# A change to a kernel

A Trainium2 kernel in raw Bass. Each change is traced through the code before it is run; then its result is given, and at the end why.

## The inputs

From the reference program:

~~~python
D_MODEL = 1024
BATCH = 1
SEQ = 1024
DEPTH = 1
CTX_LEN = 256
GRID_W = 64
D_MIX = D_MODEL
W_A = D_MIX // 4
W_B = D_MIX // 4
W_C = D_MIX // 4
W_D = D_MIX - W_A - W_B - W_C
MLSTM_HEADS = 4
MLSTM_HD = W_A // MLSTM_HEADS
MLSTM_CHUNK = 64
SGU_GROUPS = 4
SGU_GD = W_B // SGU_GROUPS
SGU_CHUNK = 128
CONV_WIDTH = 31
CONV_PAD = CONV_WIDTH // 2
S5_P = 16
S5_GROUPS = W_D // S5_P
S5_N = 64
D_FF = -(-8 * D_MODEL // (3 * 256)) * 256
ALPHA = (2 * DEPTH) ** 0.25
BETA = (8 * DEPTH) ** -0.25
LN_EPS = 1e-5
OFF_B = 4 * W_A + 4 * MLSTM_HEADS
OFF_C = OFF_B + 2 * W_B
OFF_D = OFF_C + 2 * W_C
P_IN = OFF_D + W_D
_first_inputs = first_inputs
_narrow_inputs = first_inputs
EPS = 1e-6
CONV_WIDTH_2 = 4
MIX_WIDTH = 2 * D_MODEL
ATT_HEAD_DIM = 64
ATT_WIDTH = MIX_WIDTH // 4
ATT_HEADS = ATT_WIDTH // ATT_HEAD_DIM
Q_BLOCK = 128
SSD_HEAD_DIM = 64
SSD_WIDTH = MIX_WIDTH // 2
SSD_HEADS = SSD_WIDTH // SSD_HEAD_DIM
SSD_GROUPS = 2
SSD_STATE = 128
SSD_CHUNK = 128
DT_MIN = 0.001
def setup_inputs(seed=0):
    out = dict(first_inputs(seed))
    for name, value in second_inputs(seed + 1).items():
        if name != "x":
            out[name + "_2"] = value
    return out
def setup_inputs(seed=0):
    import zlib
    import numpy as np
    out = dict(_drawn_inputs(seed))
    spreads = {}
    factors = {'s5_glu_b': 8.0,
     'norm_g_2': 6.458,
     'q_norm_g_2': 8.0,
     'k_norm_g_2': 8.0,
     'forget_b_2': 8.0,
     'ssd_conv_b_2': 64.0,
     'ssd_dt_bias_2': 2.919,
     'ssd_d_2': 200.0,
     'ssd_norm_g_2': 47.361,
     'lru_conv_b_2': 8.0,
     'lru_w_a_2': 6.585,
     'lru_b_a_2': 200.0,
     'lru_w_x_2': 3.319,
     'lru_b_x_2': 64.0}
    for name, (base, spread) in spreads.items():
        noise = np.random.default_rng([zlib.crc32(name.encode()), seed]).standard_normal(out[name].shape)
        drawn = base * np.exp(spread * noise) if base else spread * noise
        out[name] = jnp.asarray(drawn.astype(out[name].dtype))
    for name, factor in factors.items():
        out[name] = (out[name] * factor).astype(out[name].dtype)
    return out
~~~

## The kernel

This version passes the check below. Parts that the changes do not touch are left out, as marked.

~~~python
import math
from contextlib import ExitStack, contextmanager
import concourse.bass as bass
from concourse import mybir
P = 128
F32 = mybir.dt.float32
ALU = mybir.AluOpType
ACT = mybir.ActivationFunctionType
AX = mybir.AxisListType.X
PSB = 512
D = 1024
KT = D // P
T = 1024
NT = T // P
HALF = 512
TC = 256
NTC = TC // P
W_MIX = D // 4
HEADS, HD = 4, 64
O_Q, O_K, O_V, O_O, O_G = 0, W_MIX, 2 * W_MIX, 3 * W_MIX, 4 * W_MIX
O_B = O_G + 4 * HEADS
O_C = O_B + 2 * W_MIX
O_D = O_C + 2 * W_MIX
P_IN = O_D + W_MIX
CONV_W, CONV_PAD, GRID = 31, 15, 64
ROWS = T // GRID
S5G, S5P, S5N = 16, 16, 64
# ... lines 28 to 31 left out
FT = D_FF // P
ALPHA = 2.0 ** 0.25
# ... lines 34 to 52 left out
class Named:
    def __init__(self, by_name):
        self.by_name = by_name
    def __getattr__(self, name):
        return self.by_name[name]
class Arena:
    def __init__(self, tensor, size):
        self.t, self.size = tensor, size
# ... lines 61 to 76 left out
COL = {}
# ... lines 78 to 80 left out
        COL[_name] = (_at, _n)
# ... lines 82 to 92 left out
BASE = 2048
assert M_SMALL + 300 < BASE
TILE8 = KT * T
X0 = BASE
H0 = X0 + TILE8
C0 = H0 + TILE8
Z0 = C0 + KT * TC
Z_TILES = 12
KC0 = Z0 + Z_TILES * T
# ... lines 102 to 107 left out
WR0 = U5C0 + 2048
# ... lines 109 to 111 left out
def clear_if_used_up(nc, n):
    if used_semaphores[0] + n > N_SEMAPHORES:
        free = sorted(nc.released_uncleared_semaphores)
        with nc.Block() as block:
            @block.gpsimd
            def _(pool):
                first = free[0]
                for a, b in zip(free, free[1:] + [None]):
                    if b != a + 1:
                        pool.sem_clear(range(first, a + 1))
                        first = b
        used_semaphores[0] = 0
def semaphores(nc, S, ctx, prefix, names):
    n = len(names.split())
    if S.group is None:
        clear_if_used_up(nc, n)
    used_semaphores[0] += n
    return Named({n: ctx.enter_context(nc.semaphore(f"{prefix}_{n}")) for n in names.split()})
@contextmanager
def memory(S):
    if S.group is None:
        with ExitStack() as ctx:
            yield ctx
    else:
        yield S.group[0]
@contextmanager
def block_of(nc, S):
    if S.group is None:
        with nc.Block() as block:
            yield block
    else:
        yield S.group[1]
def beside(n_semaphores, *stages):
# ... lines 145 to 153 left out
                S.group = None
    return run
def psum(nc, ctx, name, *shape):
    return ctx.enter_context(nc.psum_tensor(name, [P, *shape], F32))
# ... lines 158 to 177 stand in the diff
                n = 0
                for p, pack in enumerate(PACKS):
                    at = 0
                    for name, k in pack:
# ... lines 182 to 186 left out
                        else:
                            flat = {1: "a -> a", 2: "a b -> (a b)", 3: "a b c -> (a b c)"}[len(a.shape)]
                            v = (a.rearrange(flat) if len(a.shape) > 1 else a).rearrange("(r q) -> r q", q=P)
                            sp.dma_start(rows[at:at + k, p, :], v).then_inc(s.rows, 16)
                            n += 1
                        at += k
                S.n_rows = n
                sp.dma_start(xtok, I["x"].rearrange("b (i p) d -> p (b i) d", p=P)).then_inc(s.xin, 16)
# ... lines 195 to 209 stand in the diff
                for m in (S.ones, S.t_le, S.t_ge, S.t_lt, S.t_gt):
                    pool.memset(m, 1.0).then_inc(s.memset, 1)
                pool.memset(S.mean, 1.0 / D).then_inc(s.memset, 1)
                pool.wait_ge(s.memset, 7)
                pool.affine_select(out=S.ident, in_=S.ident, compare_op=ALU.not_equal, fill=1.0, base=0,
                                   pattern=[[-1, P]], channel_multiplier=1).then_inc(s.masks, 1)
                for m, sign, op in ((S.t_le, 1, ALU.is_ge), (S.t_ge, -1, ALU.is_ge),
                                    (S.t_lt, 1, ALU.is_gt), (S.t_gt, -1, ALU.is_gt)):
                    pool.affine_select(out=m, in_=m, compare_op=op, fill=0.0, base=0, pattern=[[sign, P]],
                                       channel_multiplier=-sign).then_inc(s.masks, 1)
            @block.tensor
            def _(pe):
                pe.wait_ge(s.masks, 5)
                pe.wait_ge(s.rows, 16 * S.n_rows)
# ... lines 224 to 252 stand in the diff
                dve.wait_ge(s.dve, 1)
                for half in (slice(0, 64), slice(64, 128)):
                    nc.vector.memset(S.blk[half, half], 1.0 / 64)
                at = 0
                for p, pack in enumerate(PACKS):
                    k = sum(n for _, n in pack)
                    dve.wait_ge(s.turned, p + 1)
# ... lines 260 to 304 stand in the diff
    with memory(S) as ctx:
# ... lines 306 to 312 stand in the diff
                for j in range(4):
                    sp.dma_start(slots[j], weights(j)).then_inc(loaded[j], 16)
                if irregular:
                    for m in range(4, n_tiles):
                        sp.wait_ge(s.done, halves * (m - 3))
                        sp.dma_start(slots[m % 4], weights(m)).then_inc(loaded[m % 4], 16)
# ... lines 319 to 324 left out
            def _(pe):
                with pe.Fori(0, n_tiles // 4) as i:
                    for j in range(4):
                        pe.wait_ge(loaded[j], i * 16 + 16)
# ... lines 329 to 351 stand in the diff
                    copy_out(nc.scalar, act)
            else:
                @block.vector
                def _(dve):
                    copy_out(nc.vector, dve)
class Chain:
    def __init__(self, engine, sem):
        self.engine, self.sem, self.n = engine, sem, 0
    def __call__(self, ins):
        ins.then_inc(self.sem, 1)
        self.n += 1
        self.engine.wait_ge(self.sem, self.n)
def stage_project_1(nc, I, S):
    w = I["w_in"].rearrange("l (k p) n -> p (l k) n", p=P)
    first = [O_Q, O_Q + P, O_K, O_K + P, O_O, O_O + P, O_B, O_B + P] + [O_C + i * P for i in range(4)]
    funcs = [ACT.Copy] * 4 + [ACT.Sigmoid] * 2 + [ACT.Gelu_apprx_tanh] * 2 + [ACT.Copy] * 2 + [ACT.Sigmoid] * 2
# ... lines 368 to 374 stand in the diff
    wt = A.view(WR0, KT, n_tok)
    wd = A.view(WR0 + KT * n_tok, KT, W_MIX)
    wk = A.view(WR0 + KT * (n_tok + W_MIX), KT, W_MIX)
    w = I["w_in"].rearrange("l (k p) n -> p (l k) n", p=P)
    jobs = []
    for i in range(NT):
        tok = slice(i * P, (i + 1) * P)
        jobs.append((lambda k, tok=tok: S.hT[:, k, tok], lambda k: wt[:, k, 0:272], P, 272, "vg", i))
        jobs.append((lambda k, tok=tok: S.hT[:, k, tok], lambda k: wt[:, k, 272:528], P, 256, "sv", i))
    for i in range(NTC):
        tok = slice(i * P, (i + 1) * P)
        jobs.append((lambda k, tok=tok: S.ctxT[:, k, tok], lambda k: wt[:, k, 0:272], P, 272, "vg", NT + i))
    for j in range(S5L):
        jobs.append((lambda k, j=j: S.hT[:, k, j::S5L], lambda k: wd[:, k, :], P, 256, "s5", j))
    for j in range(S5L):
        jobs.append((lambda k, j=j: S.ctxT[:, k, j::S5L], lambda k: wd[:, k, :], S5CC, 256, "s5c", j))
# ... lines 391 to 407 stand in the diff
                for a, b, off, n in ((0, 256, O_V, 256), (256, 272, O_G, 16), (272, 528, O_B + W_MIX, 256)):
                    sp.dma_start(wt[:, :, a:b], w[:, :, off:off + n]).then_inc(s.wt, 16)
                sp.dma_start(wd, w[:, :, O_D:O_D + W_MIX]).then_inc(s.wd, 16)
                sp.dma_start(wk, w[:, :, O_K:O_K + W_MIX]).then_inc(s.wk, 16)
            @block.tensor
            def _(pe):
                pe.wait_ge(s.wt, 48)
                for n, (sta, mov, rows, cols, kind, _) in enumerate(jobs):
                    if n == 2 * NT + NTC:
# ... lines 417 to 454 stand in the diff
        cut = [slice(0, HALF), slice(HALF, T)]
# ... lines 456 to 461 stand in the diff
                            mm = pe.matmul(ps[:, h, :], S.ones, src(k)[:, cut[h]], start=(k == 0),
                                           stop=(k == n_tiles - 1))
                        mm.then_inc(s.sums, 1)
                for h in range(2):
                    pe.wait_ge(s.squared, n_tiles * (h + 1))
# ... lines 467 to 471 left out
            def _(dve):
# ... lines 473 to 479 left out
                for h in range(2):
                    dve.wait_ge(s.var, h + 1)
                    nc.vector.tensor_scalar(rs[:, cut[h]], ps[:, 2 + h, :], 1.0 / count, eps, ALU.mult, ALU.add)\
                        .then_inc(s.root, 1)
# ... lines 484 to 489 stand in the diff
            @block.scalar
            def _(act):
                for h in range(2):
                    for k in range(n_tiles):
                        if center:
# ... lines 495 to 497 left out
                for h in range(2):
                    act.wait_ge(s.root, h + 1)
                    nc.scalar.activation(rs[:, cut[h]], rs[:, cut[h]], ACT.Sqrt).then_inc(s.inverse, 1)
                for h in range(2):
                    for k in range(n_tiles):
# ... lines 503 to 513 stand in the diff
                nc.vector.memset(pad[:, :, 0:CONV_PAD], 0.0).then_inc(s.pads, 1)
                nc.vector.memset(pad[:, :, CONV_PAD + GRID:], 0.0).then_inc(s.pads, 1)
                for c in range(2):
                    nc.vector.tensor_tensor(pad[:, c * ROWS:(c + 1) * ROWS, CONV_PAD:CONV_PAD + GRID],
                                            S.z[:, 8 + c, :].rearrange("p (r t) -> p r t", r=ROWS),
# ... lines 519 to 521 left out
                for w in range(CONV_W):
                    for c in range(2):
                        src = pad[:, c * ROWS:(c + 1) * ROWS, w:w + GRID]
# ... lines 525 to 528 left out
                        else:
                            dve.wait_ge(s.taps, 2 * (w - 1) + c + 1)
                            nc.vector.scalar_tensor_tensor(out=a, in0=src, scalar=col(S, "conv_w", 2 * w + c),
                                                           in1=a, op0=ALU.mult, op1=ALU.add).then_inc(s.taps, 1)
    def final(act, k, h, cut):
# ... lines 534 to 540 stand in the diff
    ws = A.view(WR0, G, P)
    wsT = A.view(WR0 + 512, G, P)
    bs = A.view(WR0 + 1024, G, P)
    lnw = A.view(WR0 + 1536, W_MIX)
    lnb = A.view(WR0 + 1792, W_MIX)
    st = A.view(WR0 + 2048, NT, 6)
    mv = A.view(WR0 + 2100, NT, 2)
    rs = A.view(WR0 + 2120, NT)
# ... lines 549 to 554 left out
            def _(sp):
                sp.dma_start(ws, I["sgu_w"].rearrange("l g t s -> t (l g) s")).then_inc(s.ws, 16)
                sp.dma_start(bs[0:1, :, :], I["sgu_b"]).then_inc(s.rows, 16)
                sp.dma_start(lnw, I["sgu_ln_w"].broadcast_to([P, W_MIX])).then_inc(s.rows, 16)
                sp.dma_start(lnb, I["sgu_ln_b"].broadcast_to([P, W_MIX])).then_inc(s.rows, 16)
# ... lines 560 to 588 left out
            def _(act):
                act.wait_ge(s.root, 1)
                nc.scalar.activation(rs, rs, ACT.Sqrt).then_inc(s.root, 1)
# ... lines 592 to 620 left out
def stage_mlstm_gates(nc, I, S):
    A = S.arena
    N = NT + NTC
# ... lines 624 to 627 left out
    rows = A.view(C0, N * P)[0:8, :]
    first = A.view(WR0 + 500, 1)[0:8, :]
    with memory(S) as ctx:
# ... lines 631 to 633 left out
        pm = psum(nc, ctx, "mg_m", PSB)
# ... lines 635 to 637 left out
            def _(sp):
                sp.dma_start(bias, I["mlstm_gate_bias"].broadcast_to([P, 16])).then_inc(s.bias, 16)
# ... lines 640 to 679 left out
            def _(act):
                act.wait_ge(s.act, 1)
                nc.scalar.activation(e, e, ACT.Exp).then_inc(s.exped, 1)
                act.wait_ge(s.exped, 1)
                nc.scalar.activation(ln, e, ACT.Ln, bias=1.0).then_inc(s.exped, 1)
                act.wait_ge(s.act, 2)
                nc.scalar.activation(S.expn, S.expn, ACT.Exp, scale=-1.0)
# ... lines 687 to 710 left out
def stage_mlstm(nc, I, S):
    A = S.arena
    N = NT + NTC
# ... lines 714 to 724 left out
    with memory(S) as ctx:
# ... lines 726 to 729 left out
        with block_of(nc, S) as block:
            @block.tensor
            def _(pe):
# ... lines 733 to 755 left out
                for t, (h, o, i) in enumerate(tiles):
                    if t + 1 < len(tiles):
                        scores(t + 1)
                    for d in range(2):
# ... lines 760 to 763 left out
                        for j in range(a // P, b // P):
                            last = j if d == 0 else NT - 1
# ... lines 766 to 799 left out
            def _(dve):
# ... lines 801 to 805 left out
                def divide(h):
                    for d in range(2):
# ... lines 808 to 817 left out
                        else:
                            tmp = S.htmp.rearrange("p c j d -> p (c j) d")
# ... lines 820 to 841 left out
def stage_mlstm_out(nc, I, S):
    A = S.arena
    h = S.htok
    NH = NT * HEADS
# ... lines 846 to 848 left out
    rs = A.view(WR0 + 4200, NH)
    with memory(S) as ctx:
        s = semaphores(nc, S, ctx, "mo", "dve root turned out")
        ps = psum(nc, ctx, "mo_ps", 4, PSB)
# ... lines 853 to 873 left out
            def _(act):
                act.wait_ge(s.root, 1)
                nc.scalar.activation(rs, rs, ACT.Sqrt).then_inc(s.root, 1)
# ... lines 877 to 899 left out
def s5_views(S):
    A = S.arena
    V = Views()
    DT = 2 * KT
    z = Z0 + 6 * T
    V.ca = [A.view(z + i * DT * 9 * S5P, DT, 9 * S5P) for i in range(2)]
# ... lines 906 to 917 left out
    V.T = [A.view(H0, S5G, P), A.view(C0, S5G, P)]
# ... lines 919 to 924 left out
def stage_s5_params(nc, I, S):
    V = s5_views(S)
    A = S.arena
    DT = 2 * KT
    ld, dt, are, aim, x, y, k1, k2, mag, cs, sn, a1, n1, q_re, q_im, w1, w2, w3, u_re, u_im, v_re, v_im, r8, w4 = V.p
    S.s5_r8, S.s5_u = r8, (u_re, u_im)
# ... lines 931 to 1116 left out
def stage_s5(nc, I, S):
    V = s5_views(S)
    A = S.arena
    DT = 2 * KT
# ... lines 1121 to 1176 left out
            def _(act):
                for b in range(4):
                    act.wait_ge(s.out, b + 1)
                    g0 = 8 * (b // 2) + b % 2
                    nc.scalar.activation(
                        V.yc.rearrange("c j (g p) -> c g j p", g=S5G)[:, g0:g0 + 7:2, :, :],
                        po[:, b, :].rearrange("c (g j p) -> c g j p", g=4, j=S5L),
                        ACT.Gelu_apprx_tanh).then_inc(s.gelu, 1)
# ... lines 1185 to 1241 left out
    A = S.arena
# ... lines 1243 to 1246 left out
        ps = psum(nc, ctx, "s7_ps", 4, PSB)
        with block_of(nc, S) as block:
            @block.sync
            def _(sp):
                sp.dma_start(gw, I["s5_glu_w"].rearrange("l (k p) n -> p (l k) n", p=P)).then_inc(s.w, 16)
# ... lines 1252 to 1261 left out
            def _(act):
                for n in range(4):
                    m, h = n // 2, n % 2
                    act.wait_ge(s.done, n + 1)
                    nc.scalar.activation(sig[:, m, h * HALF:(h + 1) * HALF], ps[:, n, :], ACT.Sigmoid,
                                         bias=col(S, "s5_glu_b", m)).then_inc(s.sig, 1)
            @block.vector
            def _(dve):
                for m in range(2):
                    dve.wait_ge(s.sig, 2 * m + 2)
                    nc.vector.tensor_tensor(S.yT[:, 6 + m, :], V.ys[:, m, :], sig[:, m, :], ALU.mult)
# ... lines 1273 to 1277 left out
            def _(sp):
                sp.dma_start(dst, src).then_inc(s.copied, 16)
                sp.wait_ge(s.copied, 16)
# ... lines 1281 to 1287 left out
    def evac(dve, bank, m, h):
        cut = slice(h * HALF, (h + 1) * HALF)
        return dve.scalar_tensor_tensor(out=r[:, m, cut], in0=bank, scalar=S.mod[:, m + 16, 0:1],
                                        in1=S.xT[:, m, cut], op0=ALU.mult, op1=ALU.add)
# ... lines 1292 to 1298 left out
    tmp = S.arena.view(Z0 + TILE8, KT, T)
    rs = S.arena.view(Z0 + 2 * TILE8, T)
# ... lines 1301 to 1305 left out
        ring = Z0 + FT * T
        slots = [S.arena.view(ring + i * KT * P, KT, P) for i in range(4)]
        tmp = [S.arena.view(ring + 4 * KT * P + i * HALF, HALF) for i in range(4)]
        loaded = [s.w0, s.w1, s.w2, s.w3]
        ps = psum(nc, ctx, "f1_ps", 8, PSB)
# ... lines 1311 to 1338 left out
            def _(act):
                with act.Fori(0, FT // 2) as i:
                    for n in range(4):
                        act.wait_ge(s.done, i * 4 + (n + 1))
                        act.wait_ge(s.free, i * 4 + (n + 1))
                        nc.scalar.activation(tmp[n], ps[:, 2 * n, :], ACT.Silu).then_inc(s.silu, 1)
            @block.vector
            def _(dve):
                dve.sem_inc(s.free, 4)
                with dve.Fori(0, FT // 2) as i:
                    for n in range(4):
                        dve.wait_ge(s.silu, i * 4 + (n + 1))
                        nc.vector.tensor_tensor(S.hid[:, i * 2 + n // 2, (n % 2) * HALF:(n % 2 + 1) * HALF],
                                                tmp[n], ps[:, 2 * n + 1, :], ALU.mult).then_inc(s.free, 1)
# ... lines 1353 to 1357 left out
        slots = [S.arena.view(Z0 + FT * T + i * FT * P, FT, P) for i in range(2)]
        loaded = [s.w0, s.w1]
        ps = psum(nc, ctx, "f2_ps", 8, PSB)
        with block_of(nc, S) as block:
            @block.sync
            def _(sp):
                for j in range(2):
                    sp.dma_start(slots[j], w[:, :, bass.ts(j, P)]).then_inc(loaded[j], 16)
                with sp.Fori(1, KT // 2) as i:
                    for j in range(2):
                        sp.wait_ge(s.done, i * 4 + (2 * j - 2))
                        sp.dma_start(slots[j], w[:, :, bass.ts(i * 2 + j, P)]).then_inc(loaded[j], 16)
# ... lines 1370 to 1395 left out
    tmp = S.arena.view(Z0, KT, T)
    rs = S.arena.view(Z0 + TILE8, T)
# ... lines 1398 to 1409 left out
    tmp = S.arena.view(Z0, KT, T)
    rs = S.arena.view(Z0 + TILE8, T)
# ... lines 1412 to 1423 left out
        ps = psum(nc, ctx, f"{name}_ps", 8, PSB)
        views = []
        for _, n in parts:
            views.append(S.arena.view(at, KT, n))
            at += KT * n
        jobs = [(i, q) for i in range(NT) for q in range(len(parts))]
        with block_of(nc, S) as block:
            @block.sync
            def _(sp):
                for (off, n), v in zip(parts, views):
                    sp.dma_start(v, w[:, :, off:off + n]).then_inc(s.w, 16)
# ... lines 1435 to 1445 left out
            def _(act):
                for n, (i, q) in enumerate(jobs):
                    act.wait_ge(s.done, n + 1)
                    evac(nc.scalar, ps[:, n % 8, 0:parts[q][1]], i, q).then_inc(s.free, 1)
# ... lines 1450 to 1453 left out
    def evac(act, bank, i, q):
        out = (v[:, i, :], fd[:, i, 0:ATT_H], fd[:, i, ATT_H:])[q]
        return act.activation(out, bank, ACT.Copy)
    project_tokens(nc, S, "pv", w, [(V_OFF, ATT_W), (F_OFF, ATT_H), (DT_OFF, SSD_H)], FX0, evac)
def stage_att_norm(nc, I, S):
    A = S.arena
# ... lines 1460 to 1462 left out
    rs = A.view(FX0 + 2 * T, 2, T)
# ... lines 1464 to 1468 left out
        pm = psum(nc, ctx, "an_m", 4, PSB)
# ... lines 1470 to 1473 left out
            def _(sp):
                sp.dma_start(fb, I["forget_b_2"].broadcast_to([P, ATT_H])).then_inc(s.bias, 16)
# ... lines 1476 to 1536 left out
    A = S.arena
# ... lines 1538 to 1540 left out
    cb = A.view(FX0, 2, T)
# ... lines 1542 to 1551 left out
        s = semaphores(nc, S, ctx, "at", "rows rowsc masked scores logits m exped turned copied pv out inv")
# ... lines 1553 to 1680 left out
        ps = psum(nc, ctx, "ao_ps", 8, PSB)
        with block_of(nc, S) as block:
            @block.tensor
            def _(pe):
                for n in range(8):
                    m, half = n // 2, n % 2
                    for i in range(4):
                        t = pe.transpose(ps[:, n, i * P:(i + 1) * P], y[:, 4 * half + i, m * P:(m + 1) * P], S.ident)
                    t.then_inc(s.turned, 1)
            @block.vector
            def _(dve):
                for n in range(8):
                    m, cut = n // 2, slice((n % 2) * HALF, (n % 2 + 1) * HALF)
                    dve.wait_ge(s.turned, n + 1)
                    nc.vector.tensor_tensor(mix[:, m, cut], ps[:, n, :], za[:, m, cut], ALU.mult)
def dense_conv(nc, S, name, weights, n_tiles, taps, bias, out, ring_at, pad_at):
    pads = [S.arena.view(pad_at + j * (T + 4), T + 4) for j in range(4)]
    with memory(S) as ctx:
        s = semaphores(nc, S, ctx, name, "w0 w1 w2 w3 bank_free done copied conv taps zero")
        slots = [S.arena.view(ring_at + i * KT * P, KT, P) for i in range(4)]
        loaded = [s.w0, s.w1, s.w2, s.w3]
        ps = psum(nc, ctx, f"{name}_ps", 8, PSB)
# ... lines 1703 to 1753 left out
    at, _ = COL[name]
    return lambda m, w: S.cols[:, bass.ds(m + (at + w * n_tiles), 1)]
def stage_lru(nc, I, S):
    A = S.arena
    w = I["w_in_2"].rearrange("l (k p) n -> p (l k) n", p=P)
    at = QK0
# ... lines 1760 to 1762 left out
    ring = FX0 + 4 * T
    bd = A.view(FX0 + 4 * T, 8, P)
    bat, _ = COL["lru_conv_b_2"]
# ... lines 1766 to 1773 left out
        ps = psum(nc, ctx, "lr_ps", 8, PSB)
        with block_of(nc, S) as block:
            @block.sync
            def _(sp):
                sp.wait_ge(s.zero, 1)
                for n, name in enumerate(("lru_w_a_2", "lru_w_x_2")):
                    for e2 in range(2):
                        sp.dma_start(bd[64 * e2:64 * e2 + 64, 4 * n:4 * n + 4, 64 * e2:64 * e2 + 64],
                                     I[name].rearrange("l (t e) d o -> e d (l t) o", e=2)[e2]).then_inc(s.bd, 16)
# ... lines 1783 to 1849 left out
    A = S.arena
    src, dst = A.view(FD0, 192), A.view(FE0, 192)
# ... lines 1852 to 1856 left out
            def _(dve):
                nc.vector.tensor_copy(dst, src).then_inc(s.moved, 1)
def stage_project_ssd(nc, I, S):
    A = S.arena
    w = I["w_in_2"].rearrange("l (k p) n -> p (l k) n", p=P)
    xc = A.view(XC0, 12, T)
    bat, _ = COL["ssd_conv_b_2"]
# ... lines 1864 to 1871 left out
    with memory(S) as ctx:
        s = semaphores(nc, S, ctx, "st", "silu turned free")
        ps = psum(nc, ctx, "st_ps", 4, PSB)
        jobs = [(m, h) for m in range(10) for h in range(2)]
        with block_of(nc, S) as block:
            @block.scalar
            def _(act):
                for m in range(12):
                    nc.scalar.activation(xc[:, m, :], xc[:, m, :], ACT.Silu).then_inc(s.silu, 1)
# ... lines 1881 to 1891 left out
            def _(dve):
                for n, (m, h) in enumerate(jobs):
                    dve.wait_ge(s.turned, n + 1)
                    dst = xt[:, 4 * h:4 * h + 4, m * P:(m + 1) * P] if m < 8 else \
                        bt[:, 4 * h:4 * h + 4, (m - 8) * P:(m - 7) * P]
                    nc.vector.tensor_copy(dst, ps[:, n % 4, :].rearrange("p (i n) -> p i n", i=4)).then_inc(s.free, 1)
def stage_ssd(nc, I, S):
    A = S.arena
# ... lines 1900 to 1905 left out
    at = XC0
# ... lines 1907 to 1931 left out
            def _(sp):
                for dst, name in ((dtb, "ssd_dt_bias_2"), (alog, "ssd_a_log_2"), (dsk, "ssd_d_2")):
                    sp.dma_start(dst, I[name].broadcast_to([P, SSD_H])).then_inc(s.in_, 16)
# ... lines 1935 to 2088 left out
def stage_out(nc, I, S):
    A = S.arena
# ... lines 2091 to 2097 left out
    with memory(S) as ctx:
        s = semaphores(nc, S, ctx, "fo", "x w0 w1 done copied o0 o1 o2 o3")
        sent = [s.o0, s.o1, s.o2, s.o3]
        ps = psum(nc, ctx, "fo_ps", 8, PSB)
        jobs = [(q, i) for q in range(2) for i in range(NT)]
# ... lines 2103 to 2132 left out
            def _(act):
                for n, (q, i) in enumerate(jobs):
                    act.wait_ge(s.done, n + 1)
                    if n >= 4:
                        act.wait_ge(sent[n % 4], 16 * (n // 4))
                    nc.scalar.activation(ot[:, n % 4, :], ps[:, n % 8, :], ACT.Copy).then_inc(s.copied, 1)
def build(nc, I, out, upto=99, dumps=()):
    used_semaphores[0] = 0
    with ExitStack() as ctx:
        S = Views()
        S.group = None
        arena = ctx.enter_context(nc.sbuf_tensor("arena", [P, SIZE], F32))
        A = S.arena = Arena(arena, SIZE)
        S.ident, S.ones, S.mean, S.t_le, S.t_ge, S.t_lt, S.t_gt, S.blk = (
            A.view(m, P) for m in (M_IDENT, M_ONES, M_MEAN, M_TLE, M_TGE, M_TLT, M_TGT, M_BLK))
        S.cols = A.view(M_COLS, N_COLS)
        S.mod = A.view(M_MOD, 48, 2)
        S.cs = A.view(M_CS, KT, 2)
        S.sc1 = A.view(M_SC1, KT, 2)
        S.sc2 = A.view(M_SC2, KT)
        S.small = A.view(M_SMALL, 300)
        S.x_w, S.x_b, S.h_w, S.h_b = (A.view(M_WX + 8 * i, KT) for i in range(4))
        S.xT = A.view(X0, KT, T)
        S.hT = A.view(H0, KT, T)
        S.ctxT = A.view(C0, KT, TC)
        S.yT = S.hT
        S.z = A.view(Z0, Z_TILES, T)
        S.kc = A.view(KC0, 2, TC)
        S.vt = A.view(VT0, (NT + NTC) * HEADS, HD + 1)
        S.gates = A.view(GT0, NT + NTC, 16)
        S.sv = A.view(SV0, NT, W_MIX)
        S.u5 = A.view(U50, S5G, S5L, S5P)
        S.u5c = A.view(U5C0, S5G, S5L, S5P)
        S.a = A.view(M_SMALL, NT + NTC, 8)
        S.expn = A.view(M_SMALL + 80, NT, 8)
        S.M = [A.view(H0 + d * T, T)[0:8, :] for d in range(2)]
        S.htok = A.view(Z0 + 10 * T, NT * HEADS, HD).rearrange("p (i h) d -> p i h d", h=HEADS)
        S.htmp = A.view(C0, 8, HD).rearrange("p (c j) d -> p c j d", c=2)
        S.hid = A.view(Z0, FT, T)
        S.crow = A.view(C0, T)[0:ATT_H, :]
        S.out = out
        S.kept = [nc.dram_tensor(f"kept_{i}", (P, TILE8), F32, kind="Internal").ap() for i in range(2)]
        for n, stage in enumerate(STAGES):
            if n < upto:
                stage(nc, I, S)
        for i, (d, at, n) in enumerate(dumps):
            with nc.semaphore(f"dump{i}") as sd, nc.Block() as block:
                @block.sync
# ... lines 2181 to 2187 stand in the diff
          stage_lru, stage_keep_dt, stage_project_ssd, stage_ssd, stage_out]
_OUT = (1, T, D)
def kernel(**inputs):
    import numpy as _np
# ... lines 2192 to 2202 left out
~~~

## The check

Each version is built for the chip and then run in the instruction-level simulator with its race detector on. The run must end, and the outputs must be finite and agree with the reference within bounds. A version can fail by a data race, a semaphore race, a deadlock, NaN or inf, wrong values, a read of memory that it has not written, or a refusal by the build. The simulator fills memory that was never written with NaN and refuses most reads of bytes that still belong to an earlier tile. The race detector takes semaphore waits and drains, with what follows from them, as order. Queue order serves between TensorE's matmuls and transposes, except in the row-tile case below; on another engine it does not order a compute instruction's write after an earlier compute instruction's read, whatever the distance. It also counts as data races, when nothing orders them, two engines on one PSUM bank and 32-partition quadrant, reads included; two matmuls from different row tiles of one tiling mode into one bank and quadrant; and two Pool instructions in which different Q7 cores both read or both write the same 16 partitions, the cores being counted from each operand's start partition. A wait on an engine's compute instruction covers its earlier compute instructions. Most reads of SBUF or PSUM bytes last written under another tensor's name are refused, padding included.

## Change 1, to the kernel above

~~~diff
--- before.py
+++ after.py
@@ -158,20 +158,70 @@
 def col(S, name, i=0, n=1, parts=slice(0, P)):
     at, _ = COL[name]
     return S.cols[parts, at + i:at + i + n]
+MOD_N = 6 * D // HALF
+MOD_H = 2 * D // HALF
+class Modulation:
+    def __init__(self, nc, S, ctx, name, first, last, ring, rows):
+        self.nc, self.S, self.chunks, self.ring, self.rows = nc, S, list(range(first, last)), ring, rows
+        self.n = len(self.chunks)
+        slots = " ".join(f"w{i}" for i in range(len(ring)))
+        self.s = semaphores(nc, S, ctx, name, slots + " done rowc turned")
+        self.loaded = [self.s.by_name[f"w{i}"] for i in range(len(ring))]
+        self.ps = psum(nc, ctx, f"{name}_ps", 2, PSB)
+        self.turns = psum(nc, ctx, f"{name}_t", PSB)
+    def load(self, engine, w, n):
+        r = len(self.ring)
+        if n >= r:
+            engine.wait_ge(self.s.done, n - r + 1)
+        m = self.chunks[n]
+        engine.dma_start(self.ring[n % r], w[:, :, m * HALF:(m + 1) * HALF]).then_inc(self.loaded[n % r], 16)
+    def products(self, pe):
+        r, s = len(self.ring), self.s
+        def turn(n):
+            pe.wait_ge(s.rowc, n + 1)
+            for j in range(4):
+                at = 2 * (4 * n + j)
+                t = pe.transpose(self.turns[:, at:at + 2], self.rows[n % 2][:, j * P:(j + 1) * P],
+                                 self.S.ident[0:2, 0:2])
+            t.then_inc(s.turned, 1)
+        for n in range(self.n):
+            pe.wait_ge(self.loaded[n % r], 16 * (n // r + 1))
+            if n >= 2:
+                pe.wait_ge(s.rowc, n - 1)
+            for k in range(KT):
+                mm = pe.matmul(self.ps[0:2, n % 2, :], self.S.cs[:, k, :], self.ring[n % r][:, k, :],
+                               start=(k == 0), stop=(k == KT - 1))
+            mm.then_inc(s.done, 1)
+            if n:
+                turn(n - 1)
+        turn(self.n - 1)
+    def finish(self, dve):
+        s = self.s
+        for n in range(self.n):
+            dve.wait_ge(s.done, n + 1)
+            if n >= 2:
+                dve.wait_ge(s.turned, n - 1)
+            self.nc.vector.tensor_copy(self.rows[n % 2], self.ps[0:2, n % 2, :]).then_inc(s.rowc, 1)
+        dve.wait_ge(s.turned, self.n)
+        at, _ = COL["b_mod"]
+        a, m = 4 * self.chunks[0], 4 * self.n
+        return self.nc.vector.tensor_tensor(
+            self.S.mod[:, a:a + m, :], self.turns[:, 0:2 * m].rearrange("p (a b) -> p a b", b=2),
+            self.S.cols[:, at + a:at + a + m].unsqueeze(2).broadcast_to([P, m, 2]), ALU.add)
 def stage_constants(nc, I, S):
     with memory(S) as ctx:
-        s = semaphores(nc, S, ctx, "c", "memset masks rows xin cin turned bank_free cols act silu mod_w0 mod_w1 mod_w2 "
-                                     "slot_free mod_mm dve h")
+        s = semaphores(nc, S, ctx, "c", "memset masks rows xin cin turned h_out x_out cols silu dve")
         A = S.arena
         xtok = A.view(Z0, NT, D)
         ctok = A.view(Z0 + NT * D, NTC, D)
-        rows = A.view(H0, 3, P)
-        ring = [A.view(Z0 + (NT + NTC) * D + i * 4096, KT, 512) for i in range(3)]
-        mod_w = [s.mod_w0, s.mod_w1, s.mod_w2]
-        n_mod = 6 * D // 512
-        ps = psum(nc, ctx, "c_turn", 6, PSB)
-        pm = psum(nc, ctx, "c_mod", PSB)
-        n_rows_dma = 0
+        rows = A.view(Z0 + 10 * D, 3, P)
+        ring = [A.view(Z0 + 11 * D + i * KT * HALF, KT, HALF) for i in range(4)]
+        mod_rows = [A.view(Z0 + 28 * D + i * HALF, HALF)[0:2, :] for i in range(2)]
+        md = Modulation(nc, S, ctx, "ca", 0, MOD_H, ring, mod_rows)
+        B = 4
+        ps = psum(nc, ctx, "c_turn", B, PSB)
+        w_mod = I["w_mod"].rearrange("l (k p) n -> p (l k) n", p=P)
+        turns = [(k, src, n0, n) for k in range(KT) for src, n0, n in ((xtok, 0, 4), (xtok, 4, 4), (ctok, 0, 2))]
         with block_of(nc, S) as block:
             @block.sync
             def _(sp):
@@ -195,15 +245,16 @@
                 sp.dma_start(ctok, I["ctx"].rearrange("b (i p) d -> p (b i) d", p=P)).then_inc(s.cin, 16)
             @block.scalar
             def _(act):
-                for m in range(n_mod):
-                    if m >= 3:
-                        act.wait_ge(s.slot_free, m - 2)
-                    act.dma_start(ring[m % 3], I["w_mod"].rearrange("l (k p) n -> p (l k) n", p=P)[
-                        :, :, m * 512:m * 512 + 512]).then_inc(mod_w[m % 3], 16)
-                    if m == 2:
-                        act.wait_ge(s.cols, 3)
-                        nc.scalar.activation(S.cs[:, :, 0], col(S, "c", 0, 8), ACT.Silu).then_inc(s.silu, 1)
-                        nc.scalar.activation(S.cs[:, :, 1], col(S, "c_ctx", 0, 8), ACT.Silu).then_inc(s.silu, 1)
+                for n in range(md.n):
+                    md.load(act, w_mod, n)
+                act.wait_ge(s.cols, 3)
+                nc.scalar.activation(S.cs[:, :, 0], col(S, "c", 0, 8), ACT.Silu).then_inc(s.silu, 1)
+                nc.scalar.activation(S.cs[:, :, 1], col(S, "c_ctx", 0, 8), ACT.Silu).then_inc(s.silu, 1)
+                for b, (k, src, n0, n) in enumerate(turns):
+                    if src is xtok:
+                        act.wait_ge(s.turned, 3 + b + 1)
+                        nc.scalar.activation(S.xT[:, k, n0 * P:(n0 + n) * P], ps[:, (3 + b) % B, 0:n * P], ACT.Copy,
+                                             scale=ALPHA).then_inc(s.x_out, 1)
             @block.gpsimd
             def _(pool):
                 pool.memset(S.ident, 0.0).then_inc(s.memset, 1)
@@ -224,29 +275,18 @@
                 for p, pack in enumerate(PACKS):
                     k = sum(n for _, n in pack)
                     pe.transpose(ps[:, p, 0:k], rows[0:k, p, :], S.ident[0:k, 0:k]).then_inc(s.turned, 1)
+                pe.wait_ge(s.silu, 2)
+                md.products(pe)
                 pe.wait_ge(s.xin, 16)
                 pe.wait_ge(s.cin, 16)
-                b = 3
-                for k in range(KT):
-                    for src, dst_tiles in ((xtok, 4), (xtok, 8), (ctok, 2)):
-                        n0 = {4: 0, 8: 4, 2: 0}[dst_tiles]
-                        n1 = {4: 4, 8: 8, 2: 2}[dst_tiles]
-                        if b >= 6:
-                            pe.wait_ge(s.bank_free, b - 5)
-                        for i in range(n0, n1):
-                            t = pe.transpose(ps[:, b % 6, (i - n0) * P:(i - n0 + 1) * P],
-                                             src[:, i, k * P:(k + 1) * P], S.ident)
-                        t.then_inc(s.turned, 1)
-                        b += 1
-                pe.wait_ge(s.silu, 2)
-                for m in range(n_mod):
-                    pe.wait_ge(mod_w[m % 3], 16 * (m // 3 + 1))
-                    for j in range(4):
-                        for k in range(KT):
-                            mm = pe.matmul(pm[:, (4 * m + j) * 2:(4 * m + j) * 2 + 2],
-                                           ring[m % 3][:, k, j * P:(j + 1) * P], S.cs[:, k, :],
-                                           start=(k == 0), stop=(k == KT - 1))
-                    mm.then_inc(s.slot_free, 1)
+                for b, (k, src, n0, n) in enumerate(turns):
+                    old = b - B
+                    if old >= 0:
+                        pe.wait_ge(s.h_out, old + 1)
+                    for i in range(n):
+                        t = pe.transpose(ps[:, (3 + b) % B, i * P:(i + 1) * P],
+                                         src[:, n0 + i, k * P:(k + 1) * P], S.ident)
+                    t.then_inc(s.turned, 1)
             @block.vector
             def _(dve):
                 nc.vector.memset(S.blk, 0.0).then_inc(s.dve, 1)
@@ -260,45 +300,50 @@
                     nc.vector.tensor_copy(S.cols[:, at:at + k], ps[:, p, 0:k]).then_inc(s.cols, 1)
                     at += k
                 dve.wait_ge(s.cols, 3)
-                nc.vector.memset(S.small[:, 0:1], 0.0).then_inc(s.bank_free, 3)
-                b = 3
-                for k in range(KT):
-                    for n in (4, 8, 2):
-                        dve.wait_ge(s.turned, b + 1)
-                        if n == 2:
-                            dst, w = S.ctxT[:, k, :], TC
-                        else:
-                            dst, w = S.xT[:, k, (n - 4) * P:n * P], HALF
-                        nc.vector.tensor_copy(dst, ps[:, b % 6, 0:w]).then_inc(s.bank_free, 1)
-                        b += 1
-                dve.wait_ge(s.slot_free, n_mod)
-                at, _ = COL["b_mod"]
-                nc.vector.tensor_tensor(S.mod, pm[:, 0:96].rearrange("p (a b) -> p a b", b=2),
-                                        S.cols[:, at:at + 48].unsqueeze(2).broadcast_to([P, 48, 2]),
-                                        ALU.add).then_inc(s.dve, 1)
+                md.finish(dve).then_inc(s.dve, 1)
                 dve.wait_ge(s.dve, 2)
                 nc.vector.tensor_scalar(S.sc1, S.mod[:, 8:16, :], 1.0, None, ALU.add).then_inc(s.dve, 1)
+                dve.wait_ge(s.dve, 3)
+                for b, (k, src, n0, n) in enumerate(turns):
+                    dve.wait_ge(s.turned, 3 + b + 1)
+                    dve.wait_ge(s.x_out, sum(1 for t in turns[:b + 1] if t[1] is xtok))
+                    if src is ctok:
+                        dst, q = S.ctxT[:, k, :], 1
+                    else:
+                        dst, q = S.hT[:, k, n0 * P:(n0 + n) * P], 0
+                    nc.vector.tensor_scalar(dst, ps[:, (3 + b) % B, 0:n * P], S.sc1[:, k, q:q + 1],
+                                            S.mod[:, k, q:q + 1], ALU.mult, ALU.add).then_inc(s.h_out, 1)
+def stage_mod_rest(nc, I, S):
+    A = S.arena
+    with memory(S) as ctx:
+        s = semaphores(nc, S, ctx, "cc", "dve")
+        ring = [A.view(KC0 + i * KT * HALF, KT, HALF) for i in range(2)] + [A.view(WR0 + 4 * KT * P, KT, HALF)]
+        md = Modulation(nc, S, ctx, "cb", MOD_H, MOD_N, ring,
+                        [A.view(WR0 + 8 * KT * P + i * HALF, HALF)[0:2, :] for i in range(2)])
+        w_mod = I["w_mod"].rearrange("l (k p) n -> p (l k) n", p=P)
+        with block_of(nc, S) as block:
+            @block.sync
+            def _(sp):
+                for n in range(md.n):
+                    md.load(sp, w_mod, n)
+            @block.tensor
+            def _(pe):
+                md.products(pe)
+            @block.vector
+            def _(dve):
+                md.finish(dve).then_inc(s.dve, 1)
+                dve.wait_ge(s.dve, 1)
                 nc.vector.tensor_scalar(S.sc2, S.mod[:, 32:40, 0], 1.0, None, ALU.add).then_inc(s.dve, 1)
                 w, b = col(S, "ln1_w", 0, KT), col(S, "ln1_b", 0, KT)
                 nc.vector.tensor_scalar(S.x_w, w, ALPHA, None, ALU.mult)
                 nc.vector.tensor_scalar(S.x_b, b, ALPHA, None, ALU.mult)
-                dve.wait_ge(s.dve, 4)
+                dve.wait_ge(s.dve, 2)
                 nc.vector.tensor_tensor(S.h_w, w, S.sc2, ALU.mult)
                 nc.vector.tensor_tensor(S.h_b, b, S.sc2, ALU.mult).then_inc(s.dve, 1)
-                dve.wait_ge(s.dve, 5)
+                dve.wait_ge(s.dve, 3)
                 nc.vector.tensor_tensor(S.h_b, S.h_b, S.mod[:, 24:32, 0], ALU.add)
-                dve.wait_ge(s.dve, 4)
-                dve.wait_ge(s.bank_free, 3 + 3 * KT)
-                for k in range(KT):
-                    nc.vector.tensor_scalar(S.hT[:, k, :], S.xT[:, k, :], S.sc1[:, k, 0:1], S.mod[:, k, 0:1],
-                                            ALU.mult, ALU.add).then_inc(s.h, 1)
-                    nc.vector.tensor_scalar(S.ctxT[:, k, :], S.ctxT[:, k, :], S.sc1[:, k, 1:2],
-                                            S.mod[:, k, 1:2], ALU.mult, ALU.add)
-                for k in range(KT):
-                    dve.wait_ge(s.h, k + 1)
-                    nc.vector.tensor_scalar(S.xT[:, k, :], S.xT[:, k, :], ALPHA, None, ALU.mult)
 def dense(nc, S, name, weights, n_tiles, kt, moving, width, evac, ring_at, evac_engine="scalar",
-          irregular=False):
+          irregular=False, banks=8):
     halves = max(1, width // HALF)
     w = min(width, HALF)
     assert n_tiles % 4 == 0
@@ -306,7 +351,7 @@
         s = semaphores(nc, S, ctx, name, "w0 w1 w2 w3 bank_free done")
         slots = [S.arena.view(ring_at + i * kt * P, kt, P) for i in range(4)]
         loaded = [s.w0, s.w1, s.w2, s.w3]
-        ps = psum(nc, ctx, f"{name}_ps", 8, PSB)
+        ps = psum(nc, ctx, f"{name}_ps", banks, PSB)
         with block_of(nc, S) as block:
             @block.sync
             def _(sp):
@@ -329,23 +374,23 @@
                         for h in range(halves):
                             pe.wait_ge(s.bank_free, i * (4 * halves) + (halves * j + h + 1))
                             for k in range(kt):
-                                mm = pe.matmul(ps[:, 2 * j + h, 0:w], slots[j][:, k, :],
+                                mm = pe.matmul(ps[:, (2 * j + h) % banks, 0:w], slots[j][:, k, :],
                                                moving(k)[:, h * w:(h + 1) * w],
                                                start=(k == 0), stop=(k == kt - 1))
                             mm.then_inc(s.done, 1)
             def copy_out(engine, e):
-                e.sem_inc(s.bank_free, 4 * halves)
+                e.sem_inc(s.bank_free, banks // 2 * halves)
                 if irregular:
                     for m in range(n_tiles):
                         for h in range(halves):
                             e.wait_ge(s.done, halves * m + h + 1)
-                            evac(engine, ps[:, 2 * (m % 4) + h, 0:w], m, h).then_inc(s.bank_free, 1)
+                            evac(engine, ps[:, (2 * (m % 4) + h) % banks, 0:w], m, h).then_inc(s.bank_free, 1)
                     return
                 with e.Fori(0, n_tiles // 4) as i:
                     for j in range(4):
                         for h in range(halves):
                             e.wait_ge(s.done, i * (4 * halves) + (halves * j + h + 1))
-                            evac(engine, ps[:, 2 * j + h, 0:w], i * 4 + j, h).then_inc(s.bank_free, 1)
+                            evac(engine, ps[:, (2 * j + h) % banks, 0:w], i * 4 + j, h).then_inc(s.bank_free, 1)
             if evac_engine == "scalar":
                 @block.scalar
                 def _(act):
@@ -368,7 +413,7 @@
     def evac(act, bank, m, h):
         return act.activation(S.z[:, m, h * HALF:(h + 1) * HALF], bank, funcs[m])
     dense(nc, S, "p1", lambda m: w[:, :, first[m]:first[m] + P], Z_TILES, KT, lambda k: S.hT[:, k, :], T, evac,
-          WR0, irregular=True)
+          WR0, irregular=True, banks=4)
 def stage_project_tokens_1(nc, I, S):
     A = S.arena
     n_tok = W_MIX + 16 + W_MIX
@@ -391,17 +436,8 @@
     for m in range(2):
         jobs.append((lambda k, m=m: wk[:, k, m * P:(m + 1) * P], lambda k: S.ctxT[:, k, :], P, TC, "kc", m))
     with memory(S) as ctx:
-        s = semaphores(nc, S, ctx, "t1", "wt wd wk done by_dve by_act")
-        ps = psum(nc, ctx, "t1_ps", 8, PSB)
-        freed = []
-        n_act = n_dve = 0
-        for j in jobs:
-            if j[4] == "sv":
-                n_act += 1
-                freed.append((s.by_act, n_act))
-            else:
-                n_dve += 1
-                freed.append((s.by_dve, n_dve))
+        s = semaphores(nc, S, ctx, "t1", "wt wd wk done free")
+        ps = psum(nc, ctx, "t1_ps", 4, PSB)
         with block_of(nc, S) as block:
             @block.sync
             def _(sp):
@@ -417,38 +453,34 @@
                         pe.wait_ge(s.wd, 16)
                     if kind == "kc":
                         pe.wait_ge(s.wk, 16)
-                    if n >= 8:
-                        pe.wait_ge(*freed[n - 8])
+                    if n >= 4:
+                        pe.wait_ge(s.free, n - 3)
                     for k in range(KT):
-                        mm = pe.matmul(ps[0:rows, n % 8, 0:cols], sta(k), mov(k), start=(k == 0), stop=(k == KT - 1))
+                        mm = pe.matmul(ps[0:rows, n % 4, 0:cols], sta(k), mov(k), start=(k == 0), stop=(k == KT - 1))
                     mm.then_inc(s.done, 1)
+            @block.vector
+            def _(dve):
+                nc.vector.memset(S.vt[:, :, HD:HD + 1], 1.0)
             @block.scalar
             def _(act):
                 for n, (_, _, rows, cols, kind, i) in enumerate(jobs):
+                    act.wait_ge(s.done, n + 1)
+                    b = ps[0:rows, n % 4, 0:cols]
                     if kind == "sv":
-                        act.wait_ge(s.done, n + 1)
-                        nc.scalar.activation(S.sv[:, i, :], ps[:, n % 8, 0:cols], ACT.Gelu_apprx_tanh)\
-                            .then_inc(s.by_act, 1)
-            @block.vector
-            def _(dve):
-                nc.vector.memset(S.vt[:, :, HD:HD + 1], 1.0)
-                for n, (_, _, rows, cols, kind, i) in enumerate(jobs):
-                    if kind == "sv":
-                        continue
-                    dve.wait_ge(s.done, n + 1)
-                    b = ps[0:rows, n % 8, 0:cols]
-                    if kind == "vg":
-                        nc.vector.tensor_copy(S.vt[:, i * HEADS:(i + 1) * HEADS, 0:HD],
-                                              b[:, 0:256].rearrange("p (h d) -> p h d", h=HEADS))
-                        c = nc.vector.tensor_copy(S.gates[:, i, :], b[:, 256:272])
+                        c = nc.scalar.activation(S.sv[:, i, :], b, ACT.Gelu_apprx_tanh)
+                    elif kind == "vg":
+                        nc.scalar.activation(S.vt[:, i * HEADS:(i + 1) * HEADS, 0:HD],
+                                             b[:, 0:256].rearrange("p (h d) -> p h d", h=HEADS), ACT.Copy)
+                        c = nc.scalar.activation(S.gates[:, i, :], b[:, 256:272], ACT.Copy)
                     elif kind == "s5":
-                        c = nc.vector.tensor_copy(S.u5[:, :, i, :], b.rearrange("p (g q) -> p g q", g=S5G))
+                        c = nc.scalar.activation(S.u5[:, :, i, :], b.rearrange("p (g q) -> p g q", g=S5G), ACT.Copy)
                     elif kind == "s5c":
-                        c = nc.vector.tensor_copy(S.u5c[0:rows, :, i, :], b.rearrange("p (g q) -> p g q", g=S5G))
+                        c = nc.scalar.activation(S.u5c[0:rows, :, i, :], b.rearrange("p (g q) -> p g q", g=S5G),
+                                                 ACT.Copy)
                     else:
-                        c = nc.vector.tensor_copy(S.kc[:, i, :], b)
-                    c.then_inc(s.by_dve, 1)
-def normalize(nc, S, name, src, n_tiles, count, eps, center, tmp, rs, final):
+                        c = nc.scalar.activation(S.kc[:, i, :], b, ACT.Copy)
+                    c.then_inc(s.free, 1)
+def normalize(nc, S, name, src, n_tiles, count, eps, center, tmp, rs, final, source=None, scale_after=None):
     with memory(S) as ctx:
         s = semaphores(nc, S, ctx, name, "sums centered squared var root inverse scaled")
         ps = psum(nc, ctx, f"{name}_ps", 4, PSB)
@@ -456,6 +488,8 @@
         with block_of(nc, S) as block:
             @block.tensor
             def _(pe):
+                if source:
+                    pe.wait_ge(*source)
                 for h in range(2):
                     if center:
                         for k in range(n_tiles):
@@ -484,6 +518,8 @@
                     dve.wait_ge(s.inverse, h + 1)
                     nc.vector.reciprocal(rs[:, cut[h]], rs[:, cut[h]]).then_inc(s.scaled, 1)
                     dve.wait_ge(s.scaled, (n_tiles + 1) * h + 1)
+                    if scale_after:
+                        dve.wait_ge(*scale_after)
                     for k in range(n_tiles):
                         nc.vector.tensor_tensor(src(k)[:, cut[h]], src(k)[:, cut[h]], rs[:, cut[h]], ALU.mult)\
                             .then_inc(s.scaled, 1)
@@ -503,11 +539,11 @@
                         act.wait_ge(s.scaled, (n_tiles + 1) * h + k + 2)
                         final(act, k, h, cut[h])
 def stage_conv(nc, I, S):
-    pad = S.arena.view(WR0, 2 * ROWS, GRID + 2 * CONV_PAD)
-    acc = S.arena.view(WR0 + 2 * ROWS * (GRID + 2 * CONV_PAD), 2, T)
-    tmp = S.arena.view(WR0 + 2 * ROWS * (GRID + 2 * CONV_PAD) + 2 * T, 3, T)
-    with memory(S) as ctx:
-        s = semaphores(nc, S, ctx, "cv", "pads gated taps")
+    pad = S.arena.view(X0, 2 * ROWS, GRID + 2 * CONV_PAD)
+    acc = S.arena.view(X0 + 2 * ROWS * (GRID + 2 * CONV_PAD), 2, T)
+    tmp = S.arena.view(X0 + 2 * ROWS * (GRID + 2 * CONV_PAD) + 2 * T, 3, T)
+    with memory(S) as ctx:
+        s = semaphores(nc, S, ctx, "cv", "pads taps")
         with block_of(nc, S) as block:
             @block.vector
             def _(dve):
@@ -534,7 +570,7 @@
         nc.scalar.activation(S.yT[:, 4 + k, cut], acc[:, k, cut], ACT.Silu, bias=col(S, "conv_ln_b", k),
                              scale=col(S, "conv_ln_w", k))
     normalize(nc, S, "cn", lambda k: acc[:, k, :], 2, W_MIX, LN_EPS, True, lambda k: tmp[:, k, :], tmp[:, 2, :],
-              final)
+              final, source=(s.taps, 2 * CONV_W))
 def stage_sgu(nc, I, S):
     A = S.arena
     G, GD = 4, 64
@@ -2181,7 +2217,8 @@
                 def _(sp):
                     sp.dma_start(d, A.view(at, n)).then_inc(sd, 16)
                     sp.wait_ge(sd, 16)
-STAGES = [stage_constants, stage_keep_x, stage_project_1, stage_project_tokens_1, stage_conv, stage_sgu,
+STAGES = [stage_constants, beside(40, stage_project_1, stage_keep_x, stage_mod_rest),
+          beside(40, stage_project_tokens_1, stage_conv), stage_sgu,
           stage_s5_params, stage_s5, stage_s5_glu, stage_mlstm_gates, stage_mlstm, stage_mlstm_out,
           stage_back_x, stage_w_out_1, stage_ffn_in, stage_ffn_out,
           stage_keep_x2, stage_rms, stage_project_att, stage_project_att_tokens, stage_att_norm, stage_attention,
~~~

### Trace

1. Hunks in order.
 - `Modulation`: new class with `ps` (2 banks), `turns` (1 bank), semaphores `w*`, `done`, `rowc`, `turned`.
 - `stage_constants`: scratch moves to Z0+10D and up; `c_turn` shrinks to 4 banks; ACT now writes `S.xT` scaled, DVE writes `S.hT`/`S.ctxT` straight from PSUM; only chunks 0 to 3 are computed.
 - `stage_mod_rest`: new, chunks 4 to 11, plus `sc2`, `x_w`, `x_b`, `h_w`, `h_b`.
 - `dense`: `banks`; `p1` uses 4.
 - Tokens: 4 banks, all evacuation on ACT, one `free`.
 - `normalize`: `source`, `scale_after`.
 - `stage_conv`: scratch to X0, `gated` dropped.
 - `STAGES`: two `beside` groups.

2. `Modulation` shapes. `self.S.cs[:, k, :]` is [128,2] stationary, the ring slice [128,512] moving, output `ps[0:2, n % 2, :]` 512 fp32: one bank. The transpose takes [2,128] with `ident[0:2, 0:2]` to [128,2]. Eight chunks put 64 columns in `turns`. Each transpose may clear bits in that bank but not data, as the Trainium skill's PSUM page states, and nothing accumulates there.

3. `Modulation` by hand, n=0..3. PE: product 0, product 1, `turn(0)` waiting `rowc` 1; product 2 waits `rowc` 1 (bank 0 copied); `turn(1)` waits 2; product 3 waits `rowc` 2; `turn(2)`, `turn(3)`. DVE: copies 0 and 1 after `done` 1 and 2; copy 2 waits `done` 3 and `turned` 1, and `turn(0)` precedes product 2, so there is no cycle. Copy 3 waits `turned` 2, issued before product 3. At n=7: copy waits `turned` 6, which is `turn(5)`, issued after product 6. Row buffer reuse, bank reuse and the final `turned` wait of 4 or 8 are all covered.

4. Does the local index land in the right `mod` columns? `a, m = 4 * chunks[0], 4 * n`: 0,16 in the first stage and 16,32 in the second. `turns` is indexed locally from 0 and `b_mod` from `at + a`. `sc1` reads 8:16, `sc2` 32:40, shift 24:32: each has been written.

5. Stage constants, PSUM: 4+2+1=7 banks. Pack transposes use banks 0 to 2, then b=0 uses bank 3 and b=1 uses bank 0 with no `h_out` wait. Could bank 0 still be under DVE's read? PE first does `pe.wait_ge(s.silu, 2)`, and ACT's Silu follows `act.wait_ge(s.cols, 3)`, so all three copies are finished.

6. Two readers of one bank: ACT and DVE reads together would be a conflict. For b=0 DVE waits `turned` 4 and `x_out` 1; b=1 `x_out` 2; b=2 (ctok) still 2, with no ACT read; b=23 gives 16. ACT's read of b therefore precedes DVE's. PE for b=4 waits `h_out` 1, which implies ACT's read; b=23 waits 20. At b=3, ACT in bank 2 and DVE at b=2 in bank 1 differ. Closed.

7. SBUF in the stage. xtok Z0..8D, ctok to 10D, rows to 10D+384, ring 11D..27D, row pair 28D..29D. Disjoint, and none meets X0, H0 or C0. Z0 is 20480, so the end is 50176 floats. The printed token view needs WR0+8320; with the listed region sizes WR0 is about 42184, giving 50504, so this fits. The four loads need no slot wait since n never reaches 4.

8. DVE tail: `finish` makes `dve` 2, waited; `sc1` makes 3, waited, before the per-k scalars are read. `xT` = ALPHA·x and `hT` = x·sc1+shift match the removed code. The removed `S.small[:, 0:1]` memset only served the bank count.

9. Group one. PSUM 4+3=7. `mod_rest` ring: KC0..KC0+8192, then WR0+4096..WR0+8192, rows to WR0+9216, about 51400 floats or 205600 bytes. `p1` writes `S.z`, which ends at KC0, and its ring ends at WR0+4096: disjoint. `SIZE` is left out, so its bound cannot be formed; 51400 is below the roughly 53248 floats the SBUF page leaves usable. `keep_x` reads `xT`, which nobody in the group writes.

10. `dense` with 4 banks: initial credit `4 // 2 * 2` = 4. Group g waits `bank_free` g+1; g=0..3 pass, g=4 needs evacuation 0, which read bank 0; g=23 needs 20 evacuations, the last being group 19 in bank 3. Right. With banks=8 the credit is 4·halves, as formerly.

11. `mod_rest` tail: `dve` 1 covers `mod`, 2 covers `sc2`, 3 covers `h_b`; each is waited before its read. Loads wait `done` n-2 for n≥3, so slot 0 is refilled after product 0.

12. Tokens: job n waits `free` n-3, so job 4 waits 1 and job 35 waits 32; bank n%4 is released by job n-4. For "vg", `free` sits on the second activation; a wait covers the earlier one. DVE's memset of `vt[..., HD]` and ACT's 0:HD are disjoint bytes.

13. Group two: `final` writes `S.yT[:, 4 + k, cut]`, and `S.yT = S.hT`, while the token matmuls read all of `hT`. Is this a race? ACT's token program waits `done` up to 36, covering every PE read. `beside` is partly left out; if it issues stages in listed order per engine, ACT reaches `final` only afterwards. The move of all evacuation to ACT makes this order hold. In that order there is no cycle: PE's tokens need only ACT and DMA.

14. Conv scratch: 3008+2048+3072=8128 ≤ 8192 at X0, clear of `wt`, `wd`, `wk` at WR0. `xT` was saved to DRAM and the copy waited in the earlier group. Conv reads z 8..11, which tokens leave alone. PSUM is 4+4=8 banks, exactly full.

15. Conv into normalize now share a block. `source=(s.taps, 62)`: 31 taps × 2 halves give 62, so PE starts after the last tap. DVE centering follows `sums`, hence taps too; ACT squaring follows centering. The semaphore stays allocated because the group holds the context. `gated` is used in no printed line; 519 to 521 are left out, so a use there cannot be seen.

16. Weighing: no fault was found on printed lines. The riskiest new access is `final` writing `hT[:, 4:6]` beside the token matmuls; ACT's `act.wait_ge(s.done, n + 1)` for n=35 closes it. Residual doubt lies in `SIZE`, in `beside` and in the unseen conv lines. The forecast is a pass.

Verdict before the run: it passes the check (chance of passing: 83 in 100).

### Result

The version passed the check.

## Why change 1 passed

A near version failed with a data race:

~~~text
PsumBankConflict: PSUM bank conflict (core 0): Activation READ(c_turn) and the earlier DVE READ(c_turn) both use PSUM bank 6, partitions 0-31, and nothing orders them: the earlier instruction is DVE instruction #13 and engine Activation is only synchronized with DVE instructions through #10.
[cut]
~~~

From that version to this one:

~~~diff
--- before.py
+++ after.py
@@ -284,5 +284,4 @@
                     if old >= 0:
                         pe.wait_ge(s.h_out, old + 1)
-                        pe.wait_ge(s.x_out, sum(1 for t in turns[:old + 1] if t[1] is xtok))
                     for i in range(n):
                         t = pe.transpose(ps[:, (3 + b) % B, i * P:(i + 1) * P],
@@ -308,4 +307,5 @@
                 for b, (k, src, n0, n) in enumerate(turns):
                     dve.wait_ge(s.turned, 3 + b + 1)
+                    dve.wait_ge(s.x_out, sum(1 for t in turns[:b + 1] if t[1] is xtok))
                     if src is ctok:
                         dst, q = S.ctxT[:, k, :], 1
@@ -323,8 +323,8 @@
         w_mod = I["w_mod"].rearrange("l (k p) n -> p (l k) n", p=P)
         with block_of(nc, S) as block:
-            @block.gpsimd
-            def _(pool):
+            @block.sync
+            def _(sp):
                 for n in range(md.n):
-                    md.load(pool, w_mod, n)
+                    md.load(sp, w_mod, n)
             @block.tensor
             def _(pe):
~~~

ACT and DVE both read the same `c_turn` bank for each x-token turn: ACT fills `S.xT`, DVE fills `S.hT`. One `turned` increment releases both. The check counts two engines on one bank and quadrant as a race, reads included, and the Trainium skill's PSUM page states the same collision for the chip.

`dve.wait_ge(s.x_out, sum(1 for t in turns[:b + 1] if t[1] is xtok))` puts DVE's read after ACT's: DVE waits for `x_out` 1 at b=0, 2 at b=1, still 2 for the ctok turn b=2 and 16 at b=23. ACT does not read the ctok turns. PE's refill of a bank waits only for `h_out`, yet that covers both readers, since DVE's increment follows its `x_out` wait.

The near version put the `x_out` wait on PE, in front of the refill. That protected bank reuse but left the two reads of one fill unordered. Its message says so: an Activation READ and an earlier DVE READ of `c_turn`, bank 6, with Activation synchronized with DVE only through #10. The message gives no job number; with `ca_ps` and `ca_t` taking three banks first, bank 6 is likely the fourth `c_turn` bank, used by b=0.

The trace in hindsight. The forecast was right. Step 6 decided it: it names the read-against-read conflict and closes it with DVE's `x_out` wait, then shows that PE's `h_out` wait covers ACT's read as well.

Recounted: credit 4 and 20 evacuations at group 23, 36 token jobs with `free` 32 at the last, 8128 floats of conv scratch, 62 taps.

Step 13 rested on a guess about `beside`, step 15 on the unseen conv lines, steps 7 and 9 on a `WR0` of 42184 inferred past left-out lines and on an unseen `SIZE`. The pass settles these for the simulator.

To carry over. When a change gives one PSUM bank a second reading engine, check for a wait between the two readers themselves: a producer that waits for both before refilling orders only the refill, not the two reads.
